# A change to a kernel

A Trainium2 kernel in raw Bass. Each change is traced through the code before it is run; then its result is given, and at the end why.

## The inputs

From the reference program:

~~~python
D_MODEL = 1024
BATCH = 1
SEQ = 256
DEPTH = 2
CHUNK = 64
Q_BLOCK = 128
EPS = 1e-6
HEAD_DIM = 64
FOX_HEADS = 8
FOX_W = FOX_HEADS * HEAD_DIM
SB_HEADS = 8
SB_W = SB_HEADS * HEAD_DIM
MLA_HEADS = 8
MLA_Q_RANK = 384
MLA_KV_RANK = 256
MLA_NOPE = 64
MLA_ROPE = 32
MLA_V = 64
MLA_W = MLA_HEADS * MLA_V
ROPE_BASE = 10000.0
N_BRANCH = 3
D_FF = -(-8 * D_MODEL // (3 * 256)) * 256
SPLIT_WIDTHS = (3 * FOX_W, FOX_HEADS, MLA_Q_RANK, MLA_KV_RANK, MLA_ROPE, 3 * SB_W, N_BRANCH * D_MODEL)
IN_WIDTH = int(sum(SPLIT_WIDTHS))
SPLIT_POINTS = [int(p) for p in np.cumsum(SPLIT_WIDTHS)[:-1]]
GRID_W = 64
CTX_LEN = 256
NEG_INF = -1e30
NA_HEADS = 8
NA_HEAD_DIM = 64
NA_WIDTH = NA_HEADS * NA_HEAD_DIM
NA_KH = 8
NA_KW = 16
SGU_GROUPS = 8
SGU_WIDTH = D_MODEL - NA_WIDTH
SGU_GROUP_DIM = SGU_WIDTH // SGU_GROUPS
SGU_CHUNK = 128
HYB_IN = 3 * NA_WIDTH + 2 * SGU_WIDTH
RET_HEADS = 8
RET_QK_DIM = D_MODEL // RET_HEADS
RET_V_DIM = 2 * RET_QK_DIM
RET_CHUNK = 128
D_FF_2 = 2816
def setup_inputs(seed=0):
    out = dict(first_inputs(seed))
    for name, value in second_inputs(seed + 1).items():
        if name != "x":
            out[name + "_2"] = value
    return out
def setup_inputs(seed=0):
    import zlib
    import numpy as np
    out = dict(_drawn_inputs(seed))
    spreads = {}
    factors = {'b_ada': 3.357,
     'g_mla_q': 8.0,
     'g_mla_kv': 4.997,
     'na_rpb_2': 27.712,
     'ffn_conv_b_2': 5.203,
     'sgu_b_2': 2.843}
    for name, (base, spread) in spreads.items():
        noise = np.random.default_rng([zlib.crc32(name.encode()), seed]).standard_normal(out[name].shape)
        drawn = base * np.exp(spread * noise) if base else spread * noise
        out[name] = __import__('jax').numpy.asarray(drawn.astype(out[name].dtype))
    for name, factor in factors.items():
        out[name] = (out[name] * factor).astype(out[name].dtype)
    return out
~~~

## The kernel

This version passes the check below. Parts that the changes do not touch are left out, as marked.

~~~python
from contextlib import ExitStack
import numpy as np
import concourse.bass as bass
from concourse import mybir
F32 = mybir.dt.float32
F32R = mybir.dt.float32r
BF16 = mybir.dt.bfloat16
I32 = mybir.dt.int32
ACT = mybir.ActivationFunctionType
ALU = mybir.AluOpType
AX = mybir.AxisListType
P = 128
T = 256
D = 1024
KD = D // P
DEPTH = 2
H = 8
DH = 64
W = H * DH
WT = W // P
N_BRANCH = 3
MLA_Q, MLA_KV, ROPE = 384, 256, 32
KQ, KKV = MLA_Q // P, MLA_KV // P
DFF = 2816
FT = DFF // P
EPS = 1e-6
NEG = -1e30
N_ADA = 6 * KD
N_COND = 3
ADA_EARLY = 2 * KD
ADA_FIRST_PARTS = 8
# ... lines 32 to 34 left out
TILES_PER_PANEL = 8
PANEL = TILES_PER_PANEL * TILE
RING = 7
BANKS = 8
SIGMAS = 11
LAG = 2
# ... lines 41 to 50 left out
T2 = 2 * T
CONV = 3
GRID, WIN = 64, 16
# ... lines 54 to 61 left out
MISC = {}
for _name, _n in (("g_final", KD), ("gn_g", RVT), ("log_decay", 2 * H)):
    MISC[_name] = (sum(n for _, n in MISC.values()), _n)
N_MISC = sum(n for _, n in MISC.values())
# ... lines 66 to 79 left out
    chunk = np.where(j // 64 <= p // 64, 0.0, NEG)
# ... lines 81 to 85 left out
    first = np.clip(p % GRID - WIN // 2, 0, GRID - WIN)
# ... lines 87 to 108 left out
    at, out = 0, {}
# ... lines 110 to 128 left out
    at = np.cumsum([0, fox, H, mq, mkv, ROPE, 3 * W, 3 * D])
# ... lines 130 to 164 left out
    w, w_out = stationary(i["ffn_w_in_2"][j]), i["ffn_w_out_2"][j]
    for c, (first, last) in enumerate(parts_of(j)):
# ... lines 167 to 187 left out
        self.sem, self.per_layer = sem, per_layer
# ... lines 189 to 213 left out
def order_block2():
    def ffn(j):
        o = [f"norm{2 + 2 * j}"]
        for c in range(len(parts_of(j))):
# ... lines 218 to 224 stand in the diff
            o += [f"na_score{2 * i + q}" for q in range(2)] if i < H else [f"na_score{H + i}"]
        n = i - 2
# ... lines 227 to 243 left out
def two_blocks(nc, tape, ada_first_in, adas, consts, par1, cond_in, pos_in, x_in, par2_in, misc_in, ctx_in, bias_in,
# ... lines 245 to 248 left out
    ORDER = order_block1()
    GROUP = {name: g for g, name in enumerate(ORDER)}
    ORDER2 = order_block2()
    GROUP2 = {name: g for g, name in enumerate(ORDER2)}
    with ExitStack() as ctx:
        def sb(name, *shape, dt=F32):
            return ctx.enter_context(nc.sbuf_tensor(name, [P, *shape], dt))
        def semaphore(name):
            return ctx.enter_context(nc.semaphore(name))
        def signal(name, per_layer):
            return Signal(semaphore(name), per_layer)
        with nc.sbuf_tensor("ring", [P, RING, PANEL], F32) as ring:
# ... lines 261 to 264 left out
        cst = sb("cst", n_const)
        par1_all = sb("par1_all", DEPTH, N_PAR1)
        par = sb("par", N_PAR1)
        ada_sums = sb("ada_sums", N_ADA, 2)
        mod = sb("mod", N_ADA, 2)
# ... lines 270 to 273 left out
        par2 = sb("par2", DEPTH, N_PAR2)
        misc = sb("misc", N_MISC)
        gains = sb("gains", 4, 2, KD)
        ada_junk = sb("ada_junk", D, dt=BF16)
        ps = ctx.enter_context(nc.psum_tensor("ps", [P, BANKS, 512], F32))
        WORK = 26232
        with nc.sbuf_tensor("work", [P, WORK + (ADA_SLOTS + N_COND) * D], F32) as work:
# ... lines 281 to 295 left out
        def at(a, *shape):
            return shaped(work[:, a:a + int(np.prod(shape))], shape)
        def at_r(a, *shape):
# ... lines 299 to 301 left out
            with ExitStack() as held:
                if a:
                    held.enter_context(nc.sbuf_tensor(f"before_part{parts[0]}", [P, a], F32))
# ... lines 305 to 312 left out
        def const(name):
            a, n = cat[name]
            return cst[:, a:a + n]
# ... lines 316 to 318 left out
        def par2_of(j, name, a=0, n=None):
            first, width = PAR2[name]
            return par2[:, j, first + a:first + a + (width if n is None else n)]
        def misc_of(name):
            first, width = MISC[name]
            return misc[:, first:first + width]
# ... lines 325 to 327 left out
        xt = x[:, :, 0:T]
        sq = x[:, :, T:T2]
        U = place(2, KD, T)
# ... lines 331 to 352 left out
        rstds = [carve(T), keys[:, 0, 0:T], keys[:, 1, 0:T]]
# ... lines 354 to 363 left out
        rstd2 = carve(T2)
# ... lines 365 to 370 left out
        na_qk = carve(2 * WT, T2)
# ... lines 372 to 375 left out
        SGU = place(2 * WT, T2)
# ... lines 377 to 381 left out
        WIDE_SQ, WIDE_Y = BASE2, BASE2 + 12 * D
# ... lines 383 to 395 left out
        DECAY = place(2, 4, T)
# ... lines 397 to 414 left out
        late_sq = at(DECAY + 8 * T, KD, T)
# ... lines 416 to 421 left out
        loaded = {n: semaphore(f"loaded_{n}") for n in ("cst", "par1", "cond", *(f"ada{q}" for q in range(ADA_FIRST_PARTS)),
                                                        "pos", "x", "par2", "misc", "ctx", "na",
                                                        "axial", "dist", "mask")}
# ... lines 425 to 428 left out
        ADA_LATE = N_ADA - ADA_EARLY
        ada_made = signal("ada_made", ADA_LATE + 2 * ADA_EARLY)
        group_done = signal("group_done", len(ORDER))
        mod_made = signal("mod_made", 5)
        squared = signal("squared", 2 * KD)
        log_mean = signal("log_mean", 4)
# ... lines 435 to 437 left out
        u_made = signal("u_made", 2 * KD)
# ... lines 439 to 474 left out
        ffn_whole = signal("ffn_whole", FT)
        hidden_round = signal("hidden_round", FT)
        hidden_made = signal("hidden_made", FT)
        x_ready = signal("x_ready", KD)
# ... lines 479 to 495 left out
        for f in range(KD):
# ... lines 497 to 499 left out
            FREED[f"w_out{f}"], FREED[f"down{f}"] = (x_mixed, f), (x_ready, KD + f)
        for f in range(FT):
# ... lines 502 to 513 stand in the diff
        assert ADA2_BEFORE == 2 * ADA_SLOTS
        def ada2_beside(f):
# ... lines 516 to 523 stand in the diff
        mod2_made = signal("mod2_made", 2 * 10)
        y2_copied = signal("y2_copied", POSTS * KD)
        y2_added = signal("y2_added", 2 * KD)
        y2_squared = signal("y2_squared", POSTS * KD)
# ... lines 528 to 579 left out
        ret_root = signal("ret_root", H)
        ret_normed = signal("ret_normed", H)
# ... lines 582 to 588 stand in the diff
        for f in range(KD):
            FREED2[f"out1_0_{f}"] = (y2_copied, KD + f)
            for c in range(1, 3):
                FREED2[f"out1_{c}_{f}"] = (y2_added, (c - 1) * KD + f)
# ... lines 593 to 610 left out
        for f in range(RVT):
            FREED2[f"ret_g{f}"] = (ret_g_made, f)
        for h in range(H):
            FREED2[f"ret_score{h}_0"], FREED2[f"ret_score{h}_1"] = (ret_decayed, 2 * h), (ret_decayed, 2 * h + 1)
            FREED2[f"ret_o{h}"], FREED2[f"ret_mean{h}"] = (ret_copied, h), (ret_centred, h)
# ... lines 616 to 622 stand in the diff
            return 2 * n + q if n < H else H + n
# ... lines 624 to 630 stand in the diff
            b = (WT, WT + 2, 0, 2)[c]
            return sgu_in[:, b:b + 2, :].rearrange("p a b -> p (a b)")
# ... lines 633 to 640 left out
        READ, READ2 = {}, {}
# ... lines 642 to 644 left out
        def _(sp):
            for s in range(RING):
                if s == 2:
                    sp.wait_ge(loaded[f"ada{ADA_FIRST_PARTS - 1}"], 16)
# ... lines 649 to 668 left out
        def _(pe):
            tile_at = [0]
            base = [0]
            def take(n):
                panel, first = divmod(tile_at[0], TILES_PER_PANEL)
# ... lines 674 to 680 left out
            def linear(dst, moving, ready=None):
                for k, (mr, ml) in enumerate(moving):
# ... lines 683 to 685 left out
                    mm = pe.matmul(dst, lhsT=wl, rhs=mr, start=(k == 0), stop=False)
# ... lines 687 to 689 left out
                    mm = pe.matmul(dst, lhsT=wr, rhs=ml, start=False, stop=(k == len(moving) - 1))
                return mm
            def stream(dsts, blocks, ready=None):
                n = len(blocks[0])
                last = []
                for k in range(n):
# ... lines 696 to 698 left out
                    for b, dst in enumerate(dsts):
                        xr, xl = blocks[b][k]
                        mm = pe.matmul(dst, lhsT=xr, rhs=wl, start=(k == 0), stop=False)
                        if ends and b == len(dsts) - 1:
                            mm.then_inc(panel_used, 1)
                        pe.matmul(dst, lhsT=xr, rhs=wr, start=False, stop=False)
                        mm = pe.matmul(dst, lhsT=xl, rhs=wr, start=False, stop=(k == n - 1))
# ... lines 706 to 710 left out
            for l in range(DEPTH):
                base[0], tile_at[0] = l * PANELS_1, 0
                uk = pairs(u_r, u_l, KD)
                def open_bank(name):
                    START[name] = tile_at[0] // TILES_PER_PANEL
                    g = GROUP[name]
# ... lines 717 to 726 stand in the diff
                        pe.wait_ge(*sig(n, l))
                        mm = pe.matmul(dst, lhsT=const("ones"), rhs=part, start=(k == 0), stop=(k == len(parts) - 1))
                    mm.then_inc(group_done.sem, 1)
                def rows(h):
                    return slice(64 * (h % 2), 64 * (h % 2) + 64)
                def project(name, moving, ready=None):
                    linear(open_bank(name)[:, 0:T], moving, ready).then_inc(group_done.sem, 1)
                    READ[name] = tile_at[0] // TILES_PER_PANEL
                def values(branch, src_r, src_l, n_k):
                    names = [f"{branch}_v{b}" for b in range(2)]
                    blocks = [pairs(src_r, src_l, n_k, slice(b * P, (b + 1) * P)) for b in range(2)]
# ... lines 738 to 745 stand in the diff
                values("fox", u_r, u_l, KD)
# ... lines 747 to 765 left out
                def score(s):
# ... lines 767 to 769 left out
                    if b == 0:
                        pe.wait_ge(*qk_made(WT + t, l))
                        pe.wait_ge(*cum_made(0, l))
                        for q0, c0, n in ((0, 0, P), (P, P, T)):
                            pe.matmul(dst[:, c0:c0 + n], lhsT=fox_qk[r, t, q0:q0 + P], rhs=fox_qk[r, WT + t, 0:n],
                                      start=True, stop=False)
                            mm = pe.matmul(dst[:, c0:c0 + n], lhsT=const("ident")[0:H, h:h + 1].to_broadcast([H, P]),
                                           rhs=neg_cum[0:H, 0:n], start=False, stop=True)
                    elif b == 1:
# ... lines 779 to 781 left out
                        for q0, c0, n in ((0, 0, P), (P, P, T)):
                            pe.matmul(dst[:, c0:c0 + n], lhsT=mla_q[r, t, q0:q0 + P], rhs=mla_k[r, t, 0:n],
                                      start=True, stop=False)
                            mm = pe.matmul(dst[:, c0:c0 + n], lhsT=q_rope[rr, rt, q0:q0 + P], rhs=k_rope[rr, 0:n],
                                           start=False, stop=True)
                    else:
                        pe.wait_ge(*qk_made(3 * WT + t, l))
                        pe.matmul(dst[:, 0:T], lhsT=sb_qk[r, WT + t, 0:P], rhs=sb_qk[r, t, 0:T], start=True, stop=True)
                        mm = pe.matmul(dst[:, T:3 * P], lhsT=sb_qk[r, WT + t, P:T], rhs=sb_qk[r, t, P:T],
                                       start=True, stop=True)
                    mm.then_inc(group_done.sem, 1)
                def by_keys(s):
                    b, h = divmod(s, H)
                    dst = open_bank(f"keys{s}")
                    if b < 2:
                        pe.wait_ge(*probs_made(2 * s + 1, l))
                        for c in range(3):
                            mm = pe.transpose(dst[:, c * P:(c + 1) * P], probs[:, s % 3, c * P:(c + 1) * P],
                                              const("ident"))
                    else:
# ... lines 802 to 805 left out
                        mm = pe.matmul(dst[:, T:3 * P], lhsT=const("after"), rhs=keep[:, T:3 * P],
                                       start=True, stop=True)
                    mm.then_inc(group_done.sem, 1)
                def weighted_values(s):
# ... lines 810 to 820 left out
                    pe.matmul(dst[:, P:T], lhsT=v[:, 1, cols], rhs=keys[:, s % 2, T:3 * P], start=False, stop=True)\
                        .then_inc(group_done.sem, 1)
                for i in range(STEPS + 3):
# ... lines 824 to 833 left out
                    if 2 <= i < STEPS + 2:
# ... lines 835 to 846 stand in the diff
                START2[name] = tile_at[0] // TILES_PER_PANEL
                g = GROUP2[name]
                if g >= BANKS:
                    freed, n = FREED2[ORDER2[g - BANKS]]
                    pe.wait_ge(*freed(n))
                return bank2(name)
            def project2(name, moving, ready=None):
                n = moving[0][0].shape[-1]
                linear(open2(name)[:, 0:n], moving, ready).then_inc(group2_done.sem, 1)
                READ2[name] = tile_at[0] // TILES_PER_PANEL
            def stat2(name, sig, m, src, n):
                dst = open2(name)[:, 0:n]
                for k in range(KD):
                    pe.wait_ge(*sig(m * KD + k))
                    mm = pe.matmul(dst, lhsT=const("ones"), rhs=src[:, k, 0:n], start=(k == 0), stop=(k == KD - 1))
                mm.then_inc(group2_done.sem, 1)
            def values2(names, ready=None):
                blocks = [pairs(u2_r, u2_l, KD, slice(b * P, (b + 1) * P)) for b in range(4)]
                for mm in stream([open2(n) for n in names], blocks, ready):
                    mm.then_inc(group2_done.sem, 1)
                READ2[names[-1]] = tile_at[0] // TILES_PER_PANEL
            def feed_forward2(j):
# ... lines 869 to 874 left out
                for c, (first, last) in enumerate(parts_of(j)):
# ... lines 876 to 879 left out
                    for f in range(KD):
# ... lines 881 to 888 stand in the diff
                project2(f"na_qk{f}", uk)
# ... lines 890 to 892 left out
            pe.wait_ge(loaded["na"], 16 * 3)
            for t in range(WT):
                dst = open2(f"mix{t}")
                for b in range(4):
                    for g in range(2):
                        c0 = (2 * t + g) * DH
                        mm = pe.matmul(dst[64 * g:64 * g + 64, b * P:(b + 1) * P], lhsT=sgu_in[:, WT + b, c0:c0 + DH],
                                       rhs=sgu_w[:, 2 * t + g, :], start=True, stop=True)
                mm.then_inc(group2_done.sem, 1)
            values2([f"na_v{b}" for b in range(4)])
            def na_scores(n):
# ... lines 904 to 914 left out
                for q in range(2):
                    mm = pe.matmul(dst[:, q * T:(q + 1) * T], lhsT=q_t[:, T + q * P:T + (q + 1) * P], rhs=k_t[:, T:T2],
                                   start=True, stop=True)
                mm.then_inc(group2_done.sem, 1)
            def na_by_keys(n):
                for q in range(2):
# ... lines 921 to 923 left out
                    for k in range(4 if n < H else 2):
                        c = k * P if n < H else k * T + q * P
                        mm = pe.transpose(dst[:, c:c + P], na_probs[:, n % 3, q, k * P:(k + 1) * P], const("ident"))
# ... lines 927 to 1005 left out
        def _(act):
# ... lines 1007 to 1037 left out
            for l in range(DEPTH):
                base[0] = l * PANELS_1
                def finished(name):
                    act.wait_ge(*done(name, l))
                    if name in READ:
                        round_panels(READ[name] + RING)
# ... lines 1044 to 1048 left out
                def queries_keys(branch, dst, beside=None):
                    for f in range(2 * WT):
                        if beside is not None:
                            beside(f)
                        act.wait_ge(*done(f"{branch}_qk{f}", l))
# ... lines 1054 to 1060 stand in the diff
                    act.wait_ge(*log_mean(which, l))
                    act.activation(dst, dst, ACT.Exp, scale=-0.5).then_inc(rstd_made.sem, 1)
                def load_ada(t):
                    if t >= ADA_SLOTS:
# ... lines 1065 to 1074 stand in the diff
                    .then_inc(fox_soft.sem, 1)
                act.wait_ge(*fox_soft(0, l))
                act.activation(fox_l[0:H, :], fox_l[0:H, :], ACT.Exp, scale=-1.0).then_inc(fox_soft.sem, 1)
                act.wait_ge(*fox_soft(1, l))
                act.activation(fox_l[0:H, :], fox_l[0:H, :], ACT.Ln, bias=1.0).then_inc(fox_soft.sem, 1)
# ... lines 1080 to 1082 left out
                for f in range(KQ + KKV):
                    act.wait_ge(*done(f"lat{f}", l))
                    act.activation(latent[:, f, :], bank(f"lat{f}")[:, 0:T], ACT.Copy).then_inc(lat_made.sem, 1)
                    act.activation(sq[:, f, :], bank(f"lat{f}")[:, 0:T], ACT.Square).then_inc(lat_sq.sem, 1)
# ... lines 1087 to 1094 stand in the diff
                        act.activation(lat_r[:, f, :], latent[:, f, :], ACT.Copy).then_inc(lat_round.sem, 1)
                queries_keys("sb", sb_qk, lambda f: round_latent(f - 1) if f else None)
                finished("sb_v1")
                for n, dst in enumerate((mla_q, mla_k)):
                    for f in range(WT):
                        name = f"mla_{'qk'[n]}{f}"
                        act.wait_ge(*done(name, l))
                        act.activation(dst[:, f, :], bank(name)[:, 0:T], ACT.Copy).then_inc(nope_made.sem, 1)
# ... lines 1103 to 1110 left out
                def first_half(s):
                    b, h = divmod(s, H)
                    if b < 2:
                        for q, cols in enumerate(halves):
                            act.wait_ge(*max_made(2 * s + q, l))
                            act.activation(probs[:, s % 3, cols], probs[:, s % 3, cols], ACT.Exp,
                                           bias=neg_max[:, s, q:q + 1], accum_out=sums[:, s, q:q + 1])\
# ... lines 1118 to 1137 left out
                for i in range(STEPS + 3):
# ... lines 1139 to 1156 left out
                    if 2 <= i < STEPS + 2:
# ... lines 1158 to 1160 left out
                            act.wait_ge(*done(f"branch{b - 1}_{KD - 1}", l))
                        act.wait_ge(*done(f"pv{i - 2}", l))
# ... lines 1163 to 1172 stand in the diff
                    act.activation(hidden_r[:, f, :], ffn_h[:, f % 3, :], ACT.Copy).then_inc(hidden_round.sem, 1)
# ... lines 1174 to 1179 stand in the diff
                    sigmoid(ffn_e[:, f % 3, :], bank(f"ffn_gate{f}")[:, 0:T], ffn_soft, f, l)
                    finished(f"ffn_gate{f}")
                    if f >= 1:
# ... lines 1183 to 1190 stand in the diff
            def finished2(name):
                act.wait_ge(*done2(name))
                if name in READ2:
                    round_panels(min(READ2[name] + RING, sum(PANELS_2)))
            def inverse_rms2(name, dst):
                act.wait_ge(*done2(name))
                act.activation(dst, bank2(name)[:, 0:dst.shape[-1]], ACT.Ln, scale=1.0 / D, bias=const("eps"))\
                    .then_inc(log_mean2.sem, 1)
                act.wait_ge(*log_mean2(ROOT[name]))
                act.activation(dst, dst, ACT.Exp, scale=-0.5).then_inc(rstd2_made.sem, 1)
            def load_ada2(t):
                if t >= ADA_SLOTS:
                    act.wait_ge(*ada2_made(ada2_last(t - ADA_SLOTS)))
                act.dma_start(ada_slot(t), adas[DEPTH * N_ADA + t]).then_inc(ada_landed[t % ADA_SLOTS], 16)
            def load_ada2_pair(n):
# ... lines 1206 to 1220 stand in the diff
                    a.then_inc(u2_round.sem, 1)
            def outputs(m, c, n_parts, beside=None):
                for f in range(KD):
                    name = f"out{m}_{c}_{f}"
                    n = T2 if m < 2 else T
                    act.wait_ge(*done2(name))
# ... lines 1227 to 1229 left out
                    if c == n_parts - 1:
# ... lines 1231 to 1233 left out
                        act.activation(YSQ_OF[m][:, f, :], src, ACT.Square).then_inc(y2_squared.sem, 1)
# ... lines 1235 to 1239 left out
            def feed_forward2(j, beside):
# ... lines 1241 to 1243 left out
                def mids(f):
                    for half in range(2):
# ... lines 1246 to 1250 left out
                        act.activation(conv[:, half, f % 2, :], bank2(name)[:, 0:n], ACT.Identity,
                                       bias=par2_of(j, "conv_b", at, 1), scale=par2_of(j, "conv_w", 2 * FT + at, 1))\
# ... lines 1253 to 1260 left out
                def round_hidden(f):
                    g = j * FT + f
                    act.wait_ge(*conv_whole(g))
                    if f >= slots:
                        part = [c for c, (a, b) in enumerate(parts_of(j)) if a <= f - slots < b][0]
                        act.wait_ge(*done2(f"out{1 + 2 * j}_{part}_{KD - 1}"))
                    act.activation(h_r[:, f % slots, :], raw[:, f % 2, :], ACT.Copy).then_inc(hidden2_round.sem, 1)
                for c, (first, last) in enumerate(parts_of(j)):
# ... lines 1269 to 1274 left out
                    if last == FT:
# ... lines 1276 to 1290 stand in the diff
                    act.activation(na_qk[:, f, :], bank2(f"na_qk{f}"), ACT.Copy, scale=DH ** -0.5 if f < WT else 1.0)\
                        .then_inc(na_qk_made.sem, 1)
                    finished2(f"na_qk{f}")
                    if f < ADA2_PAIRS[0]:
                        load_ada2_pair(f)
            def gelu(c):
# ... lines 1297 to 1299 left out
                act.activation(t, part, ACT.Square).then_inc(gelu_sq.sem, 1)
                act.wait_ge(*gelu_in(c))
                act.activation(t, t, ACT.Exp, scale=-2.0 * (2.0 / np.pi) ** 0.5).then_inc(gelu_soft.sem, 1)
                act.wait_ge(*gelu_soft(3 * c))
                act.activation(t, t, ACT.Ln, bias=1.0).then_inc(gelu_soft.sem, 1)
                act.wait_ge(*gelu_soft(3 * c + 1))
                act.activation(t, t, ACT.Exp, scale=-1.0).then_inc(gelu_soft.sem, 1)
# ... lines 1307 to 1321 left out
                    act.activation(ln_rstd, ln_var, ACT.Ln, scale=1.0 / W, bias=const("eps")).then_inc(ln_root.sem, 1)
# ... lines 1323 to 1456 left out
        def _(dve):
# ... lines 1458 to 1499 left out
            dve.memset(ada_sums[:, :, 0:1], 0.0).then_inc(prep.sem, 1)
            dve.wait_ge(*prep(9))
            dve.wait_ge(loaded["x"], 16)
            dve.memset(ada_sums[:, :, 1:2], 0.0).then_inc(x_ready.sem, KD)
# ... lines 1504 to 1509 left out
            dve.tensor_scalar(rope_c[:, :], rope_c[:, :], -2.0, 1.0, ALU.mult, ALU.add).then_inc(prep.sem, 1)
            dve.tensor_scalar(rope_s[:, :], rope_s[:, :], const("rope_sign"), None, ALU.mult).then_inc(prep.sem, 1)
            for t in range(ADA_EARLY):
                ada_product(ada_first[:, t, :], ada_sums[:, t, 0:1], cond[:, 0, :], ada_early,
                            ada_early(t - 1) if t else None, (loaded[f"ada{t * ADA_FIRST_PARTS // ADA_EARLY}"], 16))
# ... lines 1515 to 1520 stand in the diff
                    return t.rearrange("p (a b) -> p a b", b=P)[:, 0:3:2, :]
                def ada(t):
                    landed_t = (ada_landed[t % ADA_SLOTS], l * (N_ADA // ADA_SLOTS * 16) + 16 * (t // ADA_SLOTS + 1))
                    late = t < ADA_LATE
# ... lines 1525 to 1531 left out
                    dve.tensor_tensor(mod[:, first:last, 0], ada_sums[:, first:last, 0], par_of("b_ada")[:, first:last], ALU.add)\
                        .then_inc(mod_made.sem, 1)
                    dve.wait_ge(*mod_made(n, l))
                def gain(dst, g, chunk, n):
                    dve.scalar_tensor_tensor(dst[:, :], mod[:, chunk * KD:(chunk + 1) * KD, 0], 1.0, par_of(g),
                                             ALU.add, ALU.mult).then_inc(mod_made.sem, 1)
# ... lines 1538 to 1700 left out
                for f in range(FT):
# ... lines 1702 to 1708 left out
                    dve.wait_ge(*done(f"ffn_up{f}", l))
                    dve.tensor_tensor(ffn_h[:, slot, :], ffn_gu[:, slot, :], bank(f"ffn_up{f}")[:, 0:T], ALU.mult)\
                        .then_inc(ffn_whole.sem, 1)
                    if f >= 1:
                        hidden_rest(f - 1)
# ... lines 1714 to 1719 stand in the diff
                    dve.scalar_tensor_tensor(xt[:, f, :], bank(f"down{f}")[:, 0:T], mod[:, 5 * KD + f, 0:1], xt[:, f, :],
                                             ALU.mult, ALU.add).then_inc(x_ready.sem, 1)
            def ada2(t):
                landed_t = (ada_landed[t % ADA_SLOTS], DEPTH * (N_ADA // ADA_SLOTS * 16) + 16 * (t // ADA_SLOTS + 1))
                n_cond = ada2_conds(t)
                for c in range(n_cond):
                    n = ada2_last(t) - (n_cond - 1 - c)
                    to = (ADA_EARLY + t) % N_ADA
                    ada_product(ada_slot(t), ada_sums[:, to, c:c + 1], cond[:, 1 + c, :], ada2_made,
                                ada2_made(n - 1) if n else ada_made(ADA_LATE + 2 * ADA_EARLY - 1, DEPTH - 1), landed_t)
# ... lines 1730 to 1759 stand in the diff
                        a.then_inc(scaled2.sem, 1)
                    k = n - LAG
                    if k < 0:
                        continue
                    dve.wait_ge(*u2_round((m - 1) * KD + k))
                    for cols, c in halves_of(m):
                        a = dve.scalar_tensor_tensor(u2_l[:, k, cols], SQ_OF[m][:, k, cols], mod[:, chunk * KD + k, c:c + 1],
                                                     u2_r[:, k, cols].bitcast(F32), ALU.add, ALU.subtract)
# ... lines 1768 to 1774 stand in the diff
                            a = dve.scalar_tensor_tensor(Y_OF[m][:, i, cols], Y_OF[m][:, i, cols], gains[:, kind, c, i:i + 1],
                                                         rstd2[:, cols], ALU.mult, ALU.mult)
# ... lines 1777 to 1781 left out
                    dve.tensor_tensor(x[:, k, 0:n], x[:, k, 0:n], Y_OF[m][:, k, :], ALU.add).then_inc(x2_made.sem, 1)
            def feed_forward2(j, beside):
# ... lines 1784 to 1817 left out
                for c, (first, last) in enumerate(parts_of(j)):
# ... lines 1819 to 1828 left out
                    if c > 0:
                        for f in range(KD):
                            name, y = f"out{1 + 2 * j}_{c}_{f}", Y_OF[1 + 2 * j][:, f, :]
                            ahead2(name)
# ... lines 1833 to 1844 stand in the diff
                b = na_bias[:, q].rearrange("p h (k c) -> p (h k) c", c=GRID)
                dve.tensor_tensor(b, b, const("na_mask").unsqueeze(1).to_broadcast([P, H * ROWS, GRID]), ALU.add)\
                    .then_inc(bias_masked.sem, 1)
            def gelu(c):
                part, t = gelu_part(c), sgu_t[:, c % 2, :]
                dve.wait_ge(*gelu_sq(c))
                dve.tensor_scalar(t, t, 0.044715, 1.0, ALU.mult, ALU.add).then_inc(gelu_poly.sem, 1)
# ... lines 1852 to 2046 left out
    par2 = np.zeros((P, DEPTH, N_PAR2), np.float32)
# ... lines 2048 to 2052 left out
    misc = np.concatenate([feature_major(i["g_final"]), feature_major(i["ret_gn_g_2"][0]),
                           np.broadcast_to(i["ret_log_decay_2"][0].reshape(1, -1), (P, 2 * H))], 1)
# ... lines 2055 to 2083 left out
~~~

## The check

Each version is built for the chip and then run in the instruction-level simulator with its race detector on. The run must end, and the outputs must be finite and agree with the reference within bounds. A version can fail by a data race, a semaphore race, a deadlock, NaN or inf, wrong values, a read of memory that it has not written, or a refusal by the build. The simulator fills memory that was never written with NaN and refuses most reads of bytes that still belong to an earlier tile.

## Change 1, to the kernel above

~~~diff
--- before.py
+++ after.py
@@ -218,7 +218,7 @@
             o += [f"conv{j}_{f}_{n}" for f in made_before(j, c) for n in range(2)]
             o += [f"out{1 + 2 * j}_{c}_{f}" for f in range(KD)]
         return o + [f"post{1 + 2 * j}"]
-    o = ["norm0", "norm1"] + [f"sgu_g{b}" for b in range(4)] + [f"na_qk{f}" for f in range(2 * WT)]
+    o = ["norm1", "norm0"] + [f"sgu_g{b}" for b in range(4)] + [f"na_qk{f}" for f in range(2 * WT)]
     o += [f"sgu_u{f}" for f in range(WT)] + [f"mix{t}" for t in range(WT)] + [f"na_v{b}" for b in range(4)]
     for i in range(2 * H + 3):
         if i < 2 * H:
@@ -502,12 +502,14 @@
             FREED[f"ffn_gate{f}"], FREED[f"ffn_up{f}"] = (ffn_prod, f), (ffn_whole, f)
         LAST_IN_BANK = {GROUP[name] % BANKS: FREED[name] for name in ORDER[-BANKS:]}
         assert all(freed is x_ready for freed, _ in LAST_IN_BANK.values())
+        STAT_BANK, CTX_BANK = GROUP["down0"] % BANKS, GROUP[f"ffn_up{FT - 1}"] % BANKS
         def bank(name):
-            return ps[:, GROUP[name] % BANKS]
+            return ps[:, STAT_BANK if name == "stat_mix" else GROUP[name] % BANKS]
         def done(name, l):
             return group_done(GROUP[name], l)
         NORMS, POSTS = 5, 4
-        ROOT = {name: n for n, name in enumerate(("norm0", "norm1", "post0", "norm2", "post1", "norm3", "post2", "norm4", "post3"))}
+        ROOT = {name: n for n, name in enumerate(("norm1", "norm0", "norm1x", "post0", "norm2", "post1", "norm3", "post2", "norm4", "post3"))}
+        ROOT_MADE = {name: n for n, name in enumerate(("norm1", "norm0", "norm0_root", *(list(ROOT)[2:])))}
         group2_done = signal("group2_done", len(ORDER2))
         ADA2_PAIRS = (6, 9)
         ADA2_BEFORE = N_ADA - 2 * FT
@@ -516,8 +518,10 @@
             return range(ADA_LATE + ADA2_BEFORE + 2 * f, ADA_LATE + ADA2_BEFORE + 2 * f + 2)
         ada2_made = signal("ada2_made", 2 * ADA_LATE + 2 * ADA_EARLY + ADA_LATE)
         squared2 = signal("squared2", NORMS * KD)
-        log_mean2 = signal("log_mean2", NORMS + POSTS)
-        rstd2_made = signal("rstd2_made", NORMS + POSTS)
+        log_mean2 = signal("log_mean2", NORMS + POSTS + 1)
+        rstd2_made = signal("rstd2_made", NORMS + POSTS + 2)
+        lat_power = signal("lat_power", 1)
+        final_x = signal("final_x", KD)
         scaled2 = signal("scaled2", NORMS * KD)
         u2_round = signal("u2_round", (NORMS - 1) * KD)
         u2_made = signal("u2_made", (NORMS - 1) * KD)
@@ -582,7 +586,8 @@
         ret_gated = signal("ret_gated", H)
         ret_round = signal("ret_round", H)
         ret_parted = signal("ret_parted", RVT)
-        FREED2 = {name: (log_mean2, n) for name, n in ROOT.items()}
+        FREED2 = {name: (log_mean2, n) for name, n in ROOT.items() if name != "norm1x"}
+        FREED2["norm0"] = (lat_power, 0)
         for m in range(POSTS):
             for f in range(KD):
                 FREED2[f"out{m}_0_{f}"] = (y2_squared, m * KD + f)
@@ -616,7 +621,7 @@
             FREED2[f"ret_var{h}"] = (ret_log, h)
         assert set(FREED2) == set(ORDER2)
         def bank2(name):
-            return ps[:, GROUP2[name] % BANKS]
+            return ps[:, {"norm0": STAT_BANK, "norm1": CTX_BANK}.get(name, GROUP2[name] % BANKS)]
         def done2(name):
             return group2_done(GROUP2[name])
         def na_part(n, q):
@@ -624,7 +629,9 @@
         def halves_of(m):
             return ((slice(0, T), 0), (slice(T, T2), 1)) if m < 4 else ((slice(0, T), 0),)
         wide_sq, wide_y = at(WIDE_SQ, KD, T2), at(WIDE_Y, KD, T2)
-        SQ_OF = [at(WIDE_SQ, KD, T), at(SGU, KD, T2), wide_sq, wide_sq, late_sq]
+        SQ_OF = [at(SGU, KD, 2, T), at(SGU, KD, T2), wide_sq, wide_sq, late_sq]
+        ctx_sq = at(U + 4 * T, KD, T)
+        lat_log, lat_rstd, lat_inv = rstds
         Y_OF = [wide_y, wide_y, thin_y, thin_y]
         YSQ_OF = [wide_sq, at(U2, KD, T2), ret_q, at(U2, KD, T)]
         def gelu_part(c):
@@ -717,10 +724,36 @@
                     if g >= BANKS:
                         freed, n = FREED[ORDER[g - BANKS]]
                         pe.wait_ge(*freed(n, l))
+                    elif g == STAT_BANK:
+                        pe.wait_ge(*log_mean(0, l))
                     else:
                         freed, n = LAST_IN_BANK[g]
                         pe.wait_ge(*freed(n - KD, l))
                     return bank(name)
+                def stat_part(k):
+                    dst = bank("stat_mix")[:, 0:T]
+                    pe.wait_ge(*squared(k, l + 1))
+                    mm = pe.matmul(dst, lhsT=const("ones"), rhs=sq[:, k, :], start=(k == 0), stop=(k == KD - 1))
+                    if k == KD - 1:
+                        mm.then_inc(group_done.sem, 1)
+                def stat_last(k):
+                    pe.wait_ge(*squared2(KD + k))
+                    mm = pe.matmul(bank2("norm0"), lhsT=const("ones"), rhs=SQ_OF[0][:, k, :, :].rearrange("p a t -> p (a t)"),
+                                   start=(k == 0), stop=(k == KD - 1))
+                    if k == KD - 1:
+                        mm.then_inc(group2_done.sem, 1)
+                def stat_ctx(k):
+                    pe.wait_ge(*ffn_whole(FT - 1, l))
+                    pe.wait_ge(*squared2(k))
+                    mm = pe.matmul(bank2("norm1")[:, 0:T], lhsT=const("ones"), rhs=ctx_sq[:, k, :], start=(k == 0), stop=(k == KD - 1))
+                    if k == KD - 1:
+                        mm.then_inc(group2_done.sem, 1)
+                def stat_mixed(k):
+                    dst = (open_bank("stat_ffn") if k == 0 else bank("stat_ffn"))[:, 0:T]
+                    pe.wait_ge(*squared(KD + k, l))
+                    mm = pe.matmul(dst, lhsT=const("ones"), rhs=sq[:, k, :], start=(k == 0), stop=(k == KD - 1))
+                    if k == KD - 1:
+                        mm.then_inc(group_done.sem, 1)
                 def stat(name, parts):
                     dst = open_bank(name)[:, 0:T]
                     for k, (sig, n, part) in enumerate(parts):
@@ -738,8 +771,13 @@
                     for mm in stream([open_bank(n) for n in names], blocks):
                         mm.then_inc(group_done.sem, 1)
                     READ[names[-1]] = tile_at[0] // TILES_PER_PANEL
-                pe.wait_ge(loaded["cst"], 16)
-                stat("stat_mix", [(squared, k, sq[:, k, :]) for k in range(KD)])
+                if l == 0:
+                    pe.wait_ge(loaded["cst"], 16)
+                    for k in range(KD):
+                        pe.wait_ge(*squared(k))
+                        mm = pe.matmul(bank("stat_mix")[:, 0:T], lhsT=const("ones"), rhs=sq[:, k, :],
+                                       start=(k == 0), stop=(k == KD - 1))
+                    mm.then_inc(group_done.sem, 1)
                 project("fox_f", uk, lambda k: u_made(k, l))
                 for f in range(2 * WT):
                     project(f"fox_qk{f}", uk)
@@ -835,12 +873,22 @@
                         weighted_values(i - 2)
                 for f in range(KD):
                     project(f"w_out{f}", pairs(mix_r, mix_l, KD), (lambda k: mix_made(k, l)) if f == 0 else None)
-                stat("stat_ffn", [(squared, KD + k, sq[:, k, :]) for k in range(KD)])
+                    if f >= LAG:
+                        stat_mixed(f - LAG)
+                for f in range(KD - LAG, KD):
+                    stat_mixed(f)
                 for f in range(FT):
                     project(f"ffn_gate{f}", uk, (lambda k: u_made(KD + k, l)) if f == 0 else None)
                     project(f"ffn_up{f}", uk)
                 for f in range(KD):
                     project(f"down{f}", pairs(hidden_r, hidden_l, FT), (lambda k: hidden_made(k, l)) if f == 0 else None)
+                    if l == DEPTH - 1 and f == 1:
+                        for k in range(KD):
+                            stat_ctx(k)
+                    if f >= LAG:
+                        (stat_part if l < DEPTH - 1 else stat_last)(f - LAG)
+                for f in range(KD - LAG, KD):
+                    (stat_part if l < DEPTH - 1 else stat_last)(f)
                 assert tile_at[0] == TILES_1
             base[0], tile_at[0] = DEPTH * PANELS_1, 0
             def open2(name):
@@ -881,8 +929,6 @@
                         project2(f"out{1 + 2 * j}_{c}_{f}", [(h_r[:, k % slots, :], h_l[:, k % slots, :]) for k in range(first, last)],
                                  (lambda k: hidden2_made(j * FT + first + k)) if f == 0 else None)
                 stat2(f"post{1 + 2 * j}", y2_squared, 1 + 2 * j, YSQ_OF[1 + 2 * j], n)
-            stat2("norm0", squared2, 0, SQ_OF[0], T)
-            stat2("norm1", squared2, 1, SQ_OF[1], T2)
             uk = pairs(u2_r, u2_l, KD)
             values2([f"sgu_g{b}" for b in range(4)], lambda k: u2_made(k))
             for f in range(2 * WT):
@@ -1054,7 +1100,7 @@
                         act.activation(dst[:, f, :], bank(f"{branch}_qk{f}")[:, 0:T], ACT.Copy,
                                        scale=DH ** -0.5 if f < WT else 1.0).then_inc(qk_made.sem, 1)
                         finished(f"{branch}_qk{f}")
-                def inverse_rms(which, name, n):
+                def inverse_rms(which, name, n, l):
                     dst = rstds[which % 3]
                     act.wait_ge(*done(name, l))
                     act.activation(dst, bank(name)[:, 0:T], ACT.Ln, scale=1.0 / n, bias=const("eps")).then_inc(log_mean.sem, 1)
@@ -1065,10 +1111,11 @@
                         act.wait_ge(*ada_made(ada_last(t - ADA_SLOTS), l))
                     act.dma_start(ada_slot(t), adas[l * N_ADA + t])\
                         .then_inc(ada_landed[t % ADA_SLOTS], 16)
-                for k in range(KD):
-                    act.wait_ge(*x_ready(k, l))
-                    act.activation(sq[:, k, :], xt[:, k, :], ACT.Square).then_inc(squared.sem, 1)
-                inverse_rms(0, "stat_mix", D)
+                if l == 0:
+                    for k in range(KD):
+                        act.wait_ge(*x_ready(k))
+                        act.activation(sq[:, k, :], xt[:, k, :], ACT.Square).then_inc(squared.sem, 1)
+                    inverse_rms(0, "stat_mix", D, l)
                 shifted(0, 0)
                 act.wait_ge(*done("fox_f", l))
                 act.activation(fox_l[0:H, :], bank("fox_f")[0:H, 0:T], ACT.Abs, bias=par_of("b_fox")[0:H, :])\
@@ -1087,8 +1134,8 @@
                     finished(f"lat{f}")
                 finished("k_rope")
                 finished("k_swap")
-                inverse_rms(1, "stat_q", MLA_Q)
-                inverse_rms(2, "stat_kv", MLA_KV)
+                inverse_rms(1, "stat_q", MLA_Q, l)
+                inverse_rms(2, "stat_kv", MLA_KV, l)
                 def round_latent(f):
                     if f < KQ + KKV:
                         act.wait_ge(*lat_norm(f, l))
@@ -1163,10 +1210,12 @@
                         act.activation(y_r[r, h // 2, :], bank(f"pv{i - 2}")[r, 0:T], ACT.Copy).then_inc(y_round.sem, 1)
                 round_mix(KD - 1)
                 for k in range(KD):
-                    finished(f"w_out{k}")
                     act.wait_ge(*x_mixed(k, l))
                     act.activation(sq[:, k, :], xt[:, k, :], ACT.Square).then_inc(squared.sem, 1)
-                inverse_rms(3, "stat_ffn", D)
+                    if k < KD - 1:
+                        finished(f"w_out{k}")
+                inverse_rms(3, "stat_ffn", D, l)
+                finished(f"w_out{KD - 1}")
                 shifted(1, 3)
                 def round_hidden(f):
                     act.wait_ge(*ffn_whole(f, l))
@@ -1174,6 +1223,9 @@
                 for f in range(FT):
                     if f < ADA_EARLY:
                         load_ada(ADA_LATE + f)
+                    if l == DEPTH - 1 and f == FT // 2:
+                        act.wait_ge(*u_made(2 * KD - 1, l))
+                        act.dma_start(x[:, :, T:T2], ctx_in).then_inc(loaded["ctx"], 16)
                     act.wait_ge(*done(f"ffn_gate{f}", l))
                     if f >= 3:
                         act.wait_ge(*ffn_prod(f - 3, l))
@@ -1183,8 +1235,42 @@
                         round_hidden(f - 1)
                     finished(f"ffn_up{f}")
                 round_hidden(FT - 1)
-                for f in range(KD):
-                    finished(f"down{f}")
+                if l < DEPTH - 1:
+                    for f in range(KD):
+                        act.wait_ge(*x_ready(f, l + 1))
+                        act.activation(sq[:, f, :], xt[:, f, :], ACT.Square).then_inc(squared.sem, 1)
+                        if f < KD - 1:
+                            finished(f"down{f}")
+                    inverse_rms(0, "stat_mix", D, l + 1)
+                    finished(f"down{KD - 1}")
+                else:
+                    act.wait_ge(loaded["misc"], 16)
+                    act.wait_ge(loaded["ctx"], 16)
+                    for k in range(KD):
+                        act.activation(ctx_sq[:, k, :], x[:, k, T:T2], ACT.Square).then_inc(squared2.sem, 1)
+                    for f in range(KD):
+                        act.wait_ge(*x_ready(f, DEPTH))
+                        act.activation(SQ_OF[0][:, f, 0, :], xt[:, f, :], ACT.Square)
+                        act.activation(SQ_OF[0][:, f, 1, :], xt[:, f, :], ACT.Square,
+                                       scale=misc_of("g_final")[:, f:f + 1]).then_inc(squared2.sem, 1)
+                        if f < KD - 1:
+                            finished(f"down{f}")
+                        if f == 3:
+                            act.wait_ge(*done2("norm1"))
+                            act.activation(rstd2[:, T:T2], bank2("norm1")[:, 0:T], ACT.Ln, scale=1.0 / D, bias=const("eps"))\
+                                .then_inc(log_mean2.sem, 1)
+                            act.wait_ge(*log_mean2(ROOT["norm1"]))
+                            act.activation(rstd2[:, T:T2], rstd2[:, T:T2], ACT.Exp, scale=-0.5).then_inc(rstd2_made.sem, 1)
+                    act.wait_ge(*done2("norm0"))
+                    act.activation(lat_log, bank2("norm0")[:, 0:T], ACT.Ln, scale=1.0 / D, bias=const("eps")).then_inc(log_mean2.sem, 1)
+                    act.wait_ge(*log_mean2(ROOT["norm0"]))
+                    act.activation(lat_inv, lat_log, ACT.Exp, scale=-1.0).then_inc(rstd2_made.sem, 1)
+                    act.activation(lat_rstd, lat_log, ACT.Exp, scale=-0.5).then_inc(rstd2_made.sem, 1)
+                    act.wait_ge(*lat_power(0))
+                    act.activation(rstd2[:, 0:T], lat_inv, ACT.Ln, scale=1.0 / D, bias=const("eps")).then_inc(log_mean2.sem, 1)
+                    act.wait_ge(*log_mean2(ROOT["norm1x"]))
+                    act.activation(rstd2[:, 0:T], rstd2[:, 0:T], ACT.Exp, scale=-0.5).then_inc(rstd2_made.sem, 1)
+                    finished(f"down{KD - 1}")
                 round_panels(PANELS_1 + RING)
                 made[0] = RING
             base[0] = DEPTH * PANELS_1
@@ -1206,15 +1292,15 @@
                 load_ada2(2 * n)
                 load_ada2(2 * n + 1)
             def norm_in(m, ready, chunk):
-                n = T if m in (0, 4) else T2
+                n = T if m == 4 else T2
                 for k in range(KD):
                     act.wait_ge(*ready(k))
                     act.activation(SQ_OF[m][:, k, 0:n], x[:, k, 0:n], ACT.Square).then_inc(squared2.sem, 1)
                 inverse_rms2(f"norm{m}", rstd2[:, 0:n])
-                if chunk is None:
-                    return
+                shifted2(m, chunk)
+            def shifted2(m, chunk):
                 for k in range(KD):
-                    act.wait_ge(*scaled2(m * KD + k))
+                    act.wait_ge(*scaled2((m - 1) * KD + k))
                     for cols, c in halves_of(m):
                         a = act.activation(u2_r[:, k, cols], SQ_OF[m][:, k, cols], ACT.Identity,
                                            bias=mod[:, chunk * KD + k, c:c + 1])
@@ -1276,15 +1362,12 @@
                         round_hidden(FT - 1)
                     outputs(1 + 2 * j, c, len(parts_of(j)))
             act.wait_ge(*x_ready(KD - 1, DEPTH))
-            act.dma_start(x[:, :, T:T2], ctx_in).then_inc(loaded["ctx"], 16)
             act.dma_start(na_bias, bias_in).then_inc(loaded["na"], 16)
             act.dma_start(sgu_w, sgu_w_in).then_inc(loaded["na"], 16)
             act.dma_start(sgu_b, sgu_b_in).then_inc(loaded["na"], 16)
             act.dma_start(rope_c[:, :], axial[:, 0, :]).then_inc(loaded["axial"], 16)
             act.dma_start(rope_s[:, :], axial[:, 1, :]).then_inc(loaded["axial"], 16)
-            norm_in(0, lambda k: x_ready(k, DEPTH), None)
-            act.wait_ge(loaded["ctx"], 16)
-            norm_in(1, lambda k: scaled2(k), 0)
+            shifted2(1, 0)
             def queries_keys():
                 for f in range(2 * WT):
                     act.wait_ge(*done2(f"na_qk{f}"))
@@ -1515,6 +1598,21 @@
             dve.wait_ge(loaded["par1"], 16)
             dve.wait_ge(*prep(13))
             dve.wait_ge(*ada_early(ADA_EARLY - 1))
+            def modulation2(j, first, last, n):
+                dve.tensor_tensor(mod[:, first:last, :], ada_sums[:, first:last, :],
+                                  par2_of(j, "b_ada", first, last - first).unsqueeze(2).to_broadcast([P, last - first, 2]), ALU.add)\
+                    .then_inc(mod2_made.sem, 1)
+                dve.wait_ge(*mod2_made(10 * j + n))
+            def gain2(j, n, last):
+                chunk = (1, 2, 4, 5)[n]
+                for c in range(2):
+                    m, g = mod[:, chunk * KD:(chunk + 1) * KD, c], par2_of(j, "norm_g", n * KD, KD)
+                    if n % 2 == 0:
+                        a = dve.scalar_tensor_tensor(gains[:, n, c, :], m, 1.0, g, ALU.add, ALU.mult)
+                    else:
+                        a = dve.tensor_tensor(gains[:, n, c, :], m, g, ALU.mult)
+                    a.then_inc(mod2_made.sem, 1)
+                dve.wait_ge(*mod2_made(10 * j + last))
             for l in range(DEPTH):
                 before = const("before").unsqueeze(1).to_broadcast([P, 2, P])
                 def diagonals(t):
@@ -1714,6 +1812,12 @@
                     if f < ADA_EARLY:
                         ada(ADA_LATE + f)
                 hidden_rest(FT - 1)
+                if l == DEPTH - 1:
+                    dve.wait_ge(loaded["misc"], 16)
+                    dve.wait_ge(loaded["par2"], 16)
+                    dve.wait_ge(*ada_made(ADA_LATE + 2 * ADA_EARLY - 1, l))
+                    modulation2(0, 0, ADA_EARLY, 0)
+                    gain2(0, 0, 2)
                 for f in range(KD):
                     ahead(f"down{f}", l)
                     dve.wait_ge(*done(f"down{f}", l))
@@ -1730,30 +1834,14 @@
             def ada2_pairs(first, last):
                 for t in range(2 * first, 2 * last):
                     ada2(t)
-            def modulation2(j, first, last, n):
-                dve.tensor_tensor(mod[:, first:last, :], ada_sums[:, first:last, :],
-                                  par2_of(j, "b_ada", first, last - first).unsqueeze(2).to_broadcast([P, last - first, 2]), ALU.add)\
-                    .then_inc(mod2_made.sem, 1)
-                dve.wait_ge(*mod2_made(10 * j + n))
-            def gain2(j, n, last):
-                chunk = (1, 2, 4, 5)[n]
-                for c in range(2):
-                    m, g = mod[:, chunk * KD:(chunk + 1) * KD, c], par2_of(j, "norm_g", n * KD, KD)
-                    if n % 2 == 0:
-                        a = dve.scalar_tensor_tensor(gains[:, n, c, :], m, 1.0, g, ALU.add, ALU.mult)
-                    else:
-                        a = dve.tensor_tensor(gains[:, n, c, :], m, g, ALU.mult)
-                    a.then_inc(mod2_made.sem, 1)
-                dve.wait_ge(*mod2_made(10 * j + last))
             def norm_in(m, kind, chunk):
-                dve.wait_ge(*rstd2_made(ROOT[f"norm{m}"]))
-                if m == 0:
-                    for k in range(KD):
-                        dve.scalar_tensor_tensor(xt[:, k, :], xt[:, k, :], misc_of("g_final")[:, k:k + 1], rstd2[:, 0:T],
-                                                 ALU.mult, ALU.mult).then_inc(scaled2.sem, 1)
-                    return
+                dve.wait_ge(*rstd2_made(ROOT_MADE[f"norm{m}"]))
                 for n in range(KD + LAG):
+                    if m == 1 and n + LAG < KD:
+                        final(n + LAG)
                     if n < KD:
+                        if m == 1:
+                            dve.wait_ge(*final_x(n))
                         for cols, c in halves_of(m):
                             a = dve.scalar_tensor_tensor(SQ_OF[m][:, n, cols], x[:, n, cols], gains[:, kind, c, n:n + 1],
                                                          rstd2[:, cols], ALU.mult, ALU.mult)
@@ -1768,7 +1856,7 @@
                     a.then_inc(u2_made.sem, 1)
             def norm_out(m, kind):
                 n = T2 if m < 2 else T
-                dve.wait_ge(*rstd2_made(ROOT[f"post{m}"]))
+                dve.wait_ge(*rstd2_made(ROOT_MADE[f"post{m}"]))
                 for i in range(KD + 1):
                     if i < KD:
                         for cols, c in halves_of(1 if m < 2 else 4):
@@ -1833,12 +1921,15 @@
                             dve.wait_ge(*done2(name))
                             dve.wait_ge(*(y2_copied(KD + f) if c == 1 else y2_added((c - 2) * KD + f)))
                             dve.tensor_tensor(y, y, bank2(name)[:, 0:n], ALU.add).then_inc(y2_added.sem, 1)
-            dve.wait_ge(loaded["misc"], 16)
-            dve.wait_ge(loaded["par2"], 16)
+            def final(k):
+                dve.scalar_tensor_tensor(xt[:, k, :], xt[:, k, :], misc_of("g_final")[:, k:k + 1], lat_rstd, ALU.mult, ALU.mult)                    .then_inc(final_x.sem, 1)
             dve.wait_ge(*x_ready(KD - 1, DEPTH))
-            modulation2(0, 0, ADA_EARLY, 0)
-            gain2(0, 0, 2)
-            norm_in(0, None, None)
+            dve.wait_ge(*rstd2_made(ROOT_MADE["norm0"]))
+            dve.tensor_tensor(lat_inv, lat_inv, bank2("norm0")[:, T:T2], ALU.mult).then_inc(lat_power.sem, 1)
+            dve.wait_ge(*rstd2_made(ROOT_MADE["norm0_root"]))
+            for k in range(LAG):
+                final(k)
+            dve.wait_ge(loaded["ctx"], 16)
             norm_in(1, 0, 0)
             dve.wait_ge(loaded["na"], 16 * 3)
             for q in range(2):
~~~

### Trace

1. The diff in order.
- `order_block2`: "norm1" now precedes "norm0" in ORDER2.
- Banks: `STAT_BANK` (the bank of down0) carries stat_mix and norm0; `CTX_BANK` (the bank of the last ffn_up) carries norm1. `ROOT` gains "norm1x"; `ROOT_MADE` is new.
- Signals: `log_mean2` grows by 1 and `rstd2_made` by 2; `lat_power` and `final_x` are new.
- `FREED2["norm0"]` becomes `lat_power`. `SQ_OF[0]` moves to SGU with two halves. `ctx_sq` lies at U + 4T. `lat_log, lat_rstd, lat_inv` are the three `rstds`.
- PE: `stat_part`, `stat_last`, `stat_ctx` and `stat_mixed` are interleaved with w_out and down; the old stat2 calls go.
- ACT: squares run inside the down loop, the ctx DMA is issued earlier, and the Ln/Exp chains for norm1, norm0 and norm1x are new; `norm_in` is split into `shifted2`.
- DVE: modulation2/gain2 move before the down loop; `final(k)` is new; `norm_in(1)` interleaves it; the lat_power product is new.

2. `stat_mixed`. After w_out2 it opens "stat_ffn", which lies eight groups after w_out0, so it waits `x_mixed` 0. Does group_done keep its order? Only k == 7 increments, after all w_out groups, so the count matches ORDER.

3. `stat_part` for layer 0. At f = 2 it writes down0's bank after `squared(0, 1)`. That square waits `x_ready(0, 1)`, which DVE raises after reading down0. In layer 1 the group at index STAT_BANK waits `log_mean(0, l)`, so the Ln has read the sums. The group at index 8 waits FREED of stat_mix (its entry is left out), and the squares behind that mean already require every down to have been read.

4. `stat_ctx` shares the bank of down7. It runs after down1, having waited `ffn_whole(FT - 1, l)`. Does down7 overwrite the sums before ACT reads them? Opening down7 waits only on ffn_whole, but PE first runs `stat_last(4)` after down6. That waits `squared2(KD + 4)`, a count of 13, which ACT reaches in its trip f = 4. In trip f = 3 ACT issued the norm1 Ln and waited `log_mean2(ROOT["norm1"])`. The bank has been read; closed.

5. `ctx_sq` overlays part of the ffn input. ACT writes it after `round_hidden(FT - 1)`, which waits `ffn_whole(f, l)` for f = 21, hence for the last ffn_up matmul. The ctx DMA into x columns T:T2, which are `sq`, waits `u_made(2 * KD - 1, l)`, the end of that use. Whether SGU overlays the hidden tiles rests on left-out placement lines, so nothing is concluded there.

6. Possible deadlock. ACT trip f waits `x_ready(f, DEPTH)` and then rounds panels with `finished(down f)`. The norm1 wait at f = 3 needs stat_ctx after down1, which needs the eight ctx squares issued before the loop. No cycle appears in the printed lines.

7. The norm0 read. ACT reads columns 0:T for `lat_log`, waits on log_mean2, then writes `lat_inv` with an rstd2_made increment. DVE waits for that before multiplying by `bank2("norm0")[:, T:T2]`. The Trainium skill's PSUM page says any two engines on one bank and quadrant collide, even at disjoint columns; here ACT's read has completed before DVE's starts, so there is no collision. The product takes one PSUM tensor input, which is legal.

8. Counts of `rstd2_made`. ACT's increments in order are norm1 (index 0, columns T:T2 of `rstd2`), lat_inv (index 1), lat_rstd (index 2), then the Exp on `rstd2[:, 0:T]` (index 3). `ROOT_MADE` gives norm1 = 0, norm0 = 1, norm0_root = 2, norm1x = 3, post0 = 4, and so on to 11 names, equal to NORMS + POSTS + 2. `ROOT` has 10 names, equal to NORMS + POSTS + 1. The sizes agree.

9. Who waits for index 3? The reader is `norm_in(1, 0, 0)` on DVE. Its first line is `dve.wait_ge(*rstd2_made(ROOT_MADE[f"norm{m}"]))`; with m = 1 the key is "norm1", index 0, one increment. DVE has already passed `ROOT_MADE["norm0_root"]`, index 2, so three increments are known. The fourth is not.
The halves for m = 1 are `(slice(0, T), 0), (slice(T, T2), 1)`, and the product takes `rstd2[:, cols]`. The first half therefore reads columns 0:T.

10. Could another wait order that read after the Exp? Trip n = 0 runs `final(2)`, waits `final_x(0)`, then reads `rstd2[:, 0:T]`. `final_x` is raised by DVE itself. `loaded["ctx"]` was met before the ctx squares, before the down loop. `x_ready(KD - 1, DEPTH)` is also DVE's own. The `u2_round` wait stands after the product and only from n = LAG = 2; it cannot order the n = 0 and n = 1 reads.
In the other direction, ACT's norm1x chain starts on `lat_power(0)`, and DVE raises that before `final(0)`. After it, ACT does Ln into `rstd2[:, 0:T]`, waits `log_mean2(ROOT["norm1x"])`, and does Exp in place. DVE meanwhile needs only lat_rstd, which ACT issues before this chain. The two engines run in parallel from there.

11. Middle and last trips. From n = 2 the preceding trips end in `u2_round` waits, and ACT's `shifted2(1, 0)` follows the Exp in ACT's queue, so later reads are ordered. The unprotected reads are n = 0 and n = 1. On a typical schedule DVE spends three `final` products, so the values may even be ready by then, but no semaphore says so. The key "norm1x" in `ROOT_MADE` is looked up by no printed line.

12. Remaining places. `SQ_OF[1]` overwrites `SQ_OF[0]` in SGU, but stat_last has finished by norm0's done, which precedes lat_inv. The sgu_g matmuls wait `u2_made(0)`, after `lat_power`, so reusing STAT_BANK is covered. modulation2 rewrites mod columns below ADA_EARLY = 2 * KD, while the down loop uses chunk 5; no overlap.

13. Weighing. The missing order between ACT's Ln and Exp writes of `rstd2[:, 0:T]` and DVE's n = 0 read is present on every schedule, and a race detector working on ordering reports it even if the timing happens to be kind. Stale or unwritten values would be only a consequence of a bad schedule. The forecast is a data race on SBUF.

Verdict before the run: it fails with a data race (chance of passing: 4 in 100).

### Result

The version failed with a data race.

~~~text
RaceCondition: Single-core race (core 0)
READ(work) without proper synchronization with prior op WRITE(work) which is Activation instruction #1146, but this READ is only synchronized with Activation instructions through #1145.
Prior Instruction I-17719 : ACT Activation wait:S[lat_power]>=1 out=[dt.float32@work_set:[[31352, 128], [1, 256]]] in=[dt.float32@work_set+25088:[[31352, 128], [1, 256]], dt.float32@cst_set+256:[[1347, 128], [1, 1]], 0.0009765625, 0] func=ActivationFunctionType.Ln  update:S[log_mean2]++1
Current Instruction I-22606 : DVE TensorScalarPtr wait:S[final_x]>=1 out=[dt.float32@work_set+20600:[[31352, 128], [1, 256]]] in=[dt.float32@x_set:[[4096, 128], [1, 256]], dt.float32@gains_set:[[64, 128], [1, 1]], dt.float32@work_set:[[31352, 128], [1, 256]]] op0=AluOpType.mult reverse0=False op1=AluOpType.mult reverse1=False apply_transpose=False is_tensor_scalar_addr=False is_scalar_tensor_tensor=True is_tensor_tensor_scan=False negate_second_output=False 
~~~

## Trying a fix

Steps 8 to 10 found it: DVE I-22606 reads `rstd2[:, 0:T]`, offset 0 of `work`, against ACT Ln I-17719, #1146, DVE being ordered only through #1145. `norm_in(1)` must wait for "norm1x", index 3; its opening wait also covers trips 0 and 1.

~~~diff
--- before.py
+++ after.py
@@ -1836,5 +1836,5 @@
                     ada2(t)
             def norm_in(m, kind, chunk):
-                dve.wait_ge(*rstd2_made(ROOT_MADE[f"norm{m}"]))
+                dve.wait_ge(*rstd2_made(ROOT_MADE["norm1x" if m == 1 else f"norm{m}"]))
                 for n in range(KD + LAG):
                     if m == 1 and n + LAG < KD:
~~~

The fourth `rstd2_made` increment follows ACT's Ln and Exp, so both halves of `rstd2` are final before DVE reads them. ACT's chain needs only `lat_power`, which DVE raises beforehand, so no cycle arises, and no count changes. A second fault may have been hidden: `shifted2` writes `u2_r` while `final` still reads `lat_rstd`, and their placement is likely disjoint but rests on left-out lines. A pass is the likelier result. Chance of passing: 80 in 100.

The patched version passed the check.

The run confirms that waiting for "norm1x" ends the race and that no second fault stops this version in the simulator; the patched version was not run on a chip. The patch cures the fault. It gives up the overlap of `final(2)` and of the T:T2 half of the first product with ACT's norm1x chain. A wait just before the 0:T product would keep only the overlap of `final(2)`, because `halves_of` puts the T:T2 product after it in DVE's queue; to keep the other as well, the T:T2 product would have to come first. No run tested either form. The forecast's remark on placement was a guess at left-out lines.

## Why change 1 failed

The rule is in the Trainium skill's overview page: engines run in parallel and synchronize only through semaphores. A wait on an earlier count of `rstd2_made` therefore says nothing of a range that ACT fills later. In the kernel before the change, `inverse_rms2` filled all T2 columns of `rstd2` and one increment covered them. A chip has the same hazard; DVE could use stale or half-computed values. Three `final` products before the read might hide it (not run).

The trace in hindsight. Steps 8 to 10 decided it: four increments, three known, and no other wait before the read.

Step 11 is false: "From n = 2 the preceding trips end in `u2_round` waits" and "The unprotected reads are n = 0 and n = 1". `k = n - LAG` first reaches 0 in trip n = 2, and that wait stands after the product of the same trip. So reads n = 0, 1 and 2 are unprotected, and n = 3 is the first one ordered. The opening wait of the patched version covers all three.

The patched version, with one key altered, settles the bank-reuse and deadlock questions of steps 4 and 6 in the simulator. Step 5 left the SGU placement open because its lines are left out.

To carry over. When a result once written whole is split into parts with separate semaphore counts, check that each read is ordered after the writes of every column it reads, and note for each wait in a loop whether it stands before or after the read in its trip: a wait that stands after the read orders only the reads that follow it.
